# A change to a kernel

A Trainium2 kernel in Tile. Each change is traced through the code before it is run; then its result is given, and at the end why.

## The inputs

From the reference program:

~~~python
D_MODEL = 1024
BATCH = 1
SEQ = 512
DEPTH = 1
CHUNK = 64
GDN_HEADS = 4
GDN_DK = 128
GDN_DV = 128
CONV_W = 4
GLA_HEADS = 4
GLA_DK = 64
GLA_DV = 128
GLA_RANK = 16
GLA_NORMALIZER = 16.0
HGRN_HEADS = 4
HGRN_EXPAND = 128
HGRN_DV = 128
LB_FLOOR = 1e-30
N_EXPERTS = 16
N_GROUPS = 4
EXPERTS_PER_GROUP = N_EXPERTS // N_GROUPS
TOP_K = 2
D_FF = 256
ALPHA = (2.0 * DEPTH) ** 0.25
BETA = (8.0 * DEPTH) ** -0.25
LN_EPS = 1e-5
RMS_EPS = 1e-6
GDN_QK = GDN_HEADS * GDN_DK
GDN_V = GDN_HEADS * GDN_DV
GLA_QK = GLA_HEADS * GLA_DK
GLA_V = GLA_HEADS * GLA_DV
HGRN_QK = HGRN_HEADS * HGRN_EXPAND
HGRN_V = HGRN_HEADS * HGRN_DV
SPLIT_SIZES = (GDN_QK, GDN_QK, GDN_V, GDN_HEADS, GDN_HEADS, GDN_V,
               GLA_QK, GLA_QK, GLA_V, GLA_RANK, GLA_V,
               HGRN_QK, HGRN_QK, HGRN_V, HGRN_V,
               D_MODEL, D_MODEL, D_MODEL)
SPLIT_POINTS = tuple(int(v) for v in np.cumsum(SPLIT_SIZES)[:-1])
IN_WIDTH = int(sum(SPLIT_SIZES))
~~~

The reference program's inputs, by name, type and shape:

~~~text
x: float32 [1, 512, 1024]
ln0_g: float32 [1024]
ln0_b: float32 [1024]
w_in: float32 [1, 1024, 8728]
gdn_conv: float32 [1, 4, 1536]
gdn_a_log: float32 [1, 4]
gdn_dt_bias: float32 [1, 4]
gdn_norm: float32 [1, 128]
gla_w2: float32 [1, 16, 256]
gla_b2: float32 [1, 256]
gla_norm: float32 [1, 128]
hgrn_lb_logits: float32 [1, 512]
hgrn_norm: float32 [1, 128]
w_br_a: float32 [1, 512, 1024]
w_br_b: float32 [1, 512, 1024]
w_br_c: float32 [1, 512, 1024]
w_out: float32 [1, 1024, 1024]
ln1_g: float32 [1, 1024]
ln1_b: float32 [1, 1024]
w_router: float32 [1024, 16]
router_bias: float32 [16]
w_gate: float32 [1, 16, 1024, 256]
w_up: float32 [1, 16, 1024, 256]
w_down: float32 [1, 16, 256, 1024]
ln2_g: float32 [1, 1024]
ln2_b: float32 [1, 1024]
~~~

## The kernel

This version passes the check below. Parts that the changes do not touch are left out, as marked.

~~~python
import math
from collections import deque
from contextlib import ExitStack
import concourse.bass as bass
import concourse.tile as tile
from concourse import mybir
from concourse._compat import with_exitstack
F32 = mybir.dt.float32
F32R = mybir.dt.float32r
BF = mybir.dt.bfloat16
I32 = mybir.dt.int32
U8 = mybir.dt.uint8
AF = mybir.ActivationFunctionType
ALU = mybir.AluOpType
PSUM = bass.MemoryType.PSUM
DRAM = bass.MemoryType.DRAM
P = 128
T = 512
NT = T // P
D = 1024
KD = D // P
H = 4
ALPHA = 2.0 ** 0.25
LN_EPS = 1e-5
RMS_EPS = 1e-6
LB_FLOOR = 1e-30
AQ, AK, AV, ABT, ADT, AG = 0, 512, 1024, 1536, 1540, 1544
BQ, BK, BV, BLR, BG = 2056, 2312, 2568, 3080, 3096
CQ, CF, CI, CG = 3608, 4120, 4632, 5144
MA, MB, MC = 5656, 6680, 7704
INW = 8728
# ... lines 32 to 37 left out
):
    nc = tc.nc
    V, S, G, TE = nc.vector, nc.scalar, nc.gpsimd, nc.tensor
    def dram(a, off, ap):
        return bass.AP(tensor=a.tensor, offset=a.offset + off, ap=ap)
    scrp = ctx.enter_context(tc.tile_pool(name="scrp", bufs=1))
    const = ctx.enter_context(tc.tile_pool(name="const", bufs=1))
    sm = ctx.enter_context(tc.tile_pool(name="sm", bufs=2))
    dr = ctx.enter_context(tc.tile_pool(name="dr", bufs=1, space=DRAM))
    tiles, owner = {}, {}
    freed = {F32: deque(), F32R: deque()}
    class Pages:
        def __init__(self, name, n, dt, side="left"):
            self.ctx, self.dt = ExitStack(), dt
            pool = self.ctx.enter_context(tc.tile_pool(name=name, bufs=1, side=side, reuse_waits="tile"))
# ... lines 53 to 68 left out
    def new(shape, dt=F32, last=False, long=False, at=None):
        f = freed[dt]
        i = f[-1] if last else next(i for i in f if i[0] == (at or i[0]) and not (long and i[0] in ("fy", "fo")))
        f.remove(i)
        a = view(i, shape, dt)
        owner[id(a)] = (i, dt, a)
        return a
    def drop(*aps):
        for a in aps:
            i, dt, _ = owner.pop(id(a))
            freed[dt].append(i)
    class Ring:
        def __init__(self, n, dt=F32, last=False):
            self.pages = [new((P, D), dt, last=last) for _ in range(n)]
# ... lines 83 to 87 left out
        def drop(self):
            drop(*self.pages)
    pp = ctx.enter_context(tc.tile_pool(name="pp", bufs=4, space=PSUM))
    pm = ctx.enter_context(tc.tile_pool(name="pm", bufs=4, space=PSUM))
# ... lines 92 to 95 left out
    def scr():
        return scrp.tile([P, T], F32, name="scr", tag="scr", bufs=4)
# ... lines 98 to 100 left out
    ctx.enter_context(tc.tile_pool(name="pad", bufs=1, side="right")).tile([P, 120], F32, name="pad")
    rh = Pages("rh", 8, F32R, side="right")
    stp = [new((P, 4, 2, P)) for _ in range(2)]
    def flat(a):
        return a.rearrange("p a b -> p (a b)")
    def pin(ins):
        return tc.keep_in_program_order(ins)
    class Pinned:
        def __init__(self, eng):
            self.eng = eng
        def __getattr__(self, name):
            f = getattr(self.eng, name)
            return lambda *a, **k: pin(f(*a, **k))
    def pst(pool, shape=(P, T)):
        return pool.tile(list(shape), F32, name="ps")
    xv = x.rearrange("b (n p) d -> (b n) p d", p=P)
    if True:
        vrow = new((P, P))
        nc.scalar.dma_start(vrow[0:8], dram(ln0_g, 0, [[P, 8], [1, P]]))
        nc.scalar.dma_start(vrow[8:16], dram(ln0_b, 0, [[P, 8], [1, P]]))
        nc.scalar.dma_start(vrow[16:64], dram(gdn_conv, 0, [[P, 48], [1, P]]))
# ... lines 122 to 128 stand in the diff
        G.affine_select(out=ident, in_=ident, pattern=[[-1, P]], compare_op=ALU.not_equal,
                        fill=1.0, base=0, channel_multiplier=1)
        def cols(a, n, name):
            t = const.tile([P, n], F32, name=name)
            with tc.issue_after(started.ins):
                nc.scalar.dma_start(t, dram(a, 0, [[1, P], [P, n]]))
            return t
        def rsqrt(src, n, eps, scale, nm="rs", V=V):
            a = sm.tile([P, 4, n], F32, name=nm, bufs=2)
            r = sm.tile([P, n], F32, name=nm + "o", bufs=3)
            v, y, t = a[:, 0], a[:, 1], a[:, 2]
            V.tensor_scalar(v, src, scale, eps, op0=ALU.mult, op1=ALU.add)
            V.tensor_scalar(y.bitcast(I32), v.bitcast(I32), 1, None, op0=ALU.logical_shift_right)
            V.tensor_scalar(y.bitcast(I32), y.bitcast(I32), -1.0, float(0x5f3759df), op0=ALU.mult, op1=ALU.add)
            V.tensor_scalar(v, v, -0.5, None, op0=ALU.mult)
            for i in range(3):
                o = r if i == 2 else y
                if n == 1:
                    V.tensor_scalar(t, y, y, v, op0=ALU.mult, op1=ALU.mult)
                else:
                    V.tensor_mul(t, y, y)
                    V.tensor_mul(t, t, v)
                V.scalar_tensor_tensor(o, t, 1.5, y, op0=ALU.add, op1=ALU.mult)
# ... lines 152 to 213 stand in the diff
            hk, lk = hT[0][k // 2][:, k % 2], hT[1][k // 2][:, k % 2]
            started = X.activation(hf, pk[k], AF.Identity, bias=b0[:, k:k + 1], scale=g0[:, k:k + 1])
            if k % 3 < 2:
                W.tensor_copy(hk, hf)
# ... lines 218 to 226 stand in the diff
        G.affine_select(out=U, in_=ones, pattern=[[1, P]], compare_op=ALU.is_ge,
                        fill=0.0, base=0, channel_multiplier=-1)
        masks = new((P, 8, P))
        LS = masks[:, 7]
        G.affine_select(out=LS, in_=ones, pattern=[[-1, P]], compare_op=ALU.is_gt,
                        fill=0.0, base=0, channel_multiplier=1)
        lmask, cmask = {}, {}
        behind = G.tensor_copy(nr0[:, NT - 1, 4:5], hT[1][KD // 2 - 1][:, 1, 0:1].bitcast(F32))
        with tc.issue_after(behind.ins):
            for si, s in enumerate((2, 4, 8, 16, 32, 64, 128)):
# ... lines 237 to 240 left out
                G.affine_select(out=v, in_=v, pattern=[[-s, P // s], [0, hf]], compare_op=ALU.is_ge,
                                fill=0.0, base=0, channel_multiplier=1)
                G.affine_select(out=v, in_=v, pattern=[[s, P // s], [0, hf]], compare_op=ALU.is_ge,
                                fill=0.0, base=hf - 1, channel_multiplier=-1)
                lmask[s] = lm
            for s in lmask:
                cm = const.tile([P, 64], U8, name=f"cm{s}")
# ... lines 248 to 251 left out
            for u in range(0, P, 32):
                b = slice(u, u + 32)
                G.tensor_copy(cmk[b, 0], ident[b, b])
                G.tensor_copy(cmk[b, 1:6], masks[b, 0:5, b])
    drop(*xt, vrow)
    def split(src, h=None, l=None, pinned=False, V=V):
        shp = list(src.shape)
        a = whs(shp, F32R) if h is None else h
        b = wls(shp, F32R) if l is None else l
        S.copy(a, src)
        i = V.tensor_sub(b, src, a.bitcast(F32))
        if pinned:
            pin(i)
        return a, b
    def w_half(a, row, col, stride):
        raw = raws((P, 4, 256))
        nc.sync.dma_start(raw, dram(a, row * stride + col, [[stride, P], [stride * P, 4], [1, 256]]))
        with tc.issue_after(started.ins):
            return split(raw)
    def mm3(ps, w, h, k0, k1, start=True, stop=True):
        for k in range(k0, k1):
            TE.matmul(ps, w(0, k), h(0, k), start=start and k == k0, stop=False)
            TE.matmul(ps, w(0, k), h(1, k), start=False, stop=False)
            last = TE.matmul(ps, w(1, k), h(0, k), start=False, stop=stop and k == k1 - 1)
        return last
    def pairs(t, sl=slice(0, T)):
# ... lines 278 to 289 stand in the diff
                yield
    def tm_steps(col, consume):
        ps = [pst(pp), pst(pp)]
        for u in range(2):
            w = w_half(w_in, 512 * u, col, INW)
            for n in range(NT):
                mm3(ps[n // 2][:, (n % 2) * 256:(n % 2) * 256 + 256], pairs(hT, slice(n * P, (n + 1) * P)),
                    seg(w, slice(0, 256)), 4 * u, 4 * u + 4, u == 0 and n % 2 == 0, u == 1 and n % 2 == 1)
                if u and n % 2:
                    for i in (n - 1, n):
                        consume(i, ps[i // 2][:, (i % 2) * 256:(i % 2) * 256 + 256])
                yield
    def proj_cm(col, consume):
        for _ in cm_steps(col, consume):
            pass
    class Filler:
        def __init__(self):
            self.q, self.begun = deque(), None
        def add(self, steps):
            self.q.append(steps)
            return steps
        def __call__(self, n, spare=0):
            while n and self.q:
                if self.q[0] is not self.begun and len(freed[F32]) < spare:
                    return
                self.begun = self.q[0]
                try:
                    next(self.q[0])
                    n -= 1
                except StopIteration:
                    self.q.popleft()
        def until(self, steps):
            while steps in self.q:
                self(1)
    fill = Filler()
# ... lines 325 to 331 stand in the diff
        else:
            with tc.issue_after(act[0].ins):
                i = f()
        act[0] = i
        return i
    def exp_ln():
        after(lambda: S.preload_act_table_set("natural_log_exp_and_others"))
    def sigm(dst, src):
        V.tensor_scalar(dst, src, -1.0, 88.0, op0=ALU.mult, op1=ALU.min)
        S.activation(dst, dst, AF.Exp)
        S.activation(dst, dst, AF.Ln, bias=1.0)
        S.activation(dst, dst, AF.Exp, scale=-1.0)
    def conv_to(dst, base, table):
        def f(c, ps):
            y = scr()
            j0 = base + c
            S.activation(y, ps, AF.Copy, scale=convw[:, 3, j0:j0 + 1])
            for j in (2, 1, 0):
                sh = 3 - j
                V.scalar_tensor_tensor(y[:, sh:], ps[:, :T - sh], convw[:, j, j0:j0 + 1],
                                       y[:, sh:], op0=ALU.mult, op1=ALU.add)
            if table:
                after(lambda: S.activation(dst[:, c], y, AF.Silu))
            else:
                sigm(dst[:, c], y)
                V.tensor_mul(dst[:, c], dst[:, c], y)
        return f
# ... lines 359 to 436 stand in the diff
            return sm.tile([P, n], F32, name="sa" + nm)
        def four(f):
            for q in range(NL // 4):
                f(slice(4 * q, 4 * q + 4), [(c, 4 * q + c, slice(c * P, (c + 1) * P)) for c in range(4)])
        gsel = new((P, NL, P))
        gated = G.tensor_mul(gsel, bcol(gd, NL), brow(LS, NL))
        dec = new((P, NL, P))
        def f(qs, cs):
            ps = pst(pm)
            for c, i, sl in cs:
                TE.matmul(ps[:, sl], gsel[:, i], U, start=True, stop=True)
            after(lambda: S.activation(flat(dec[:, qs]), ps, AF.Exp))
            G.tensor_mul(dec[:, qs], dec[:, qs], brow(U, 4))
# ... lines 450 to 457 stand in the diff
                ps = pst(pm)
                for c, i, sl in cs:
                    TE.transpose(ps[:, sl], src[:, i], ident)
                if ss is not None:
                    for c, i, sl in cs:
                        sq = sm.tile([P, P], F32, name="sq", tag="sq", bufs=2)
                        S.activation(sq, ps[:, sl], AF.Square, accum_out=ss[:, i:i + 1])
                if dst is not None:
# ... lines 466 to 487 stand in the diff
                    TE.matmul(ps[:, sl], kb[:, i], rhs[:, i], start=True, stop=True)
                for c, i, sl in cs:
# ... lines 490 to 499 stand in the diff
        Mc, Ec, Dc, Gc = (cp[:, j] for j in range(4))
        mc = new((P, 4, NL, 32))
        for u in B32:
            EN.tensor_copy(Mc[u], Mt[u, :, u])
        mk = lambda j: cmk[:, j][:, None, :].to_broadcast([P, NL, 32])
        with tc.issue_after(gated.ins):
            G.memset(Gc, 0.0)
        V.tensor_mul(Ec, Mc, mk(1))
# ... lines 508 to 511 left out
        for li, s in enumerate((4, 8, 16, 32)):
# ... lines 513 to 518 left out
            ps = pst(pm, (P, NL, 16))
            tiny(ps, mc[:, li], hv(Dc)[:, :, :, 0])
            S.copy(hv(Gc)[:, :, :, 0], half(ps))
            fill(3, 8)
            ps = pst(pm, (P, NL, 16))
# ... lines 524 to 527 left out
            fill(3, 8)
            yield
        E, Gl, Dm = (new((P, NL, P)) for _ in range(3))
        with tc.issue_after(gated.ins):
# ... lines 532 to 534 left out
        for s in (64, 128):
            def blocks(qs, cs):
                hf = s // 2
                bl = [(slice(u, u + hf), slice(u + hf, u + s)) for u in range(0, P, s)]
                ps = pst(pm, (P, 4, hf))
                for c, i, sl in cs:
                    for u, v in bl:
                        TE.matmul(ps[v, c], Mt[u, i, v], Dc[u, i] if s == 64 else Dm[u, i, u], start=True, stop=True)
                for u, v in bl:
                    S.copy(Gl[v, qs, u], ps[v])
                fill(3, 8)
                ps = pst(pm, (P, 4, hf))
                for c, i, sl in cs:
                    for u, v in bl:
                        TE.matmul(ps[u, c], Gl[v, i, u], E[v, i, v], start=True, stop=True)
                for u, v in bl:
                    V.tensor_scalar(E[u, qs, v], ps[u], -1.0, None, op0=ALU.mult)
                if s < P:
                    ps = pst(pm, (P, 4, s))
                    for c, i, sl in cs:
                        TE.transpose(ps[:s, c], E[:s, i, :s], ident[:s, :s])
                    S.copy(Dm[:s, qs, :s], ps[:s])
# ... lines 557 to 562 stand in the diff
            V.tensor_mul(Es[:, qs], E[:, qs], bcol(ne[:, qs], 4))
            ps = pst(pm)
            for c, i, sl in cs:
                TE.matmul(ps[:, sl], ktok[:, i], Es[:, i], start=True, stop=True)
            S.copy(flat(WT[:, qs]), ps)
        four(f)
        drop(Es)
        G.tensor_mul(ktok, ktok, bcol(ksc, NL))
        yield
        oA = new((P, NL, P), long=True)
        St = None
        W2 = 2 * P
        hs = [(h, slice(h * P, (h + 1) * P)) for h in range(2)]
        for n in range(NT):
            psz = pst(pm)
            for h, sl in hs:
                i = h * NT + n
                TE.matmul(psz[:, sl], E[:, i], vtok[:, i], start=True, stop=n == 0)
# ... lines 581 to 583 left out
            S.copy(flat(z), psz[:, :W2])
            pso = pst(pm)
            if n:
                for h, sl in hs:
                    TE.matmul(pso[:, W2 + h * P:W2 + (h + 1) * P], qb[:, h * NT + n], St[:, h], start=True, stop=True)
            if n < NT - 1:
# ... lines 590 to 597 left out
                else:
                    S.copy(flat(Sn), psz[:, W2:])
            for h, sl in hs:
                TE.matmul(pso[:, sl], at[:, h * NT + n], z[:, h], start=True, stop=True)
            for h, sl in hs:
                i = h * NT + n
                S.activation(oA[:, i], pso[:, sl], AF.Copy, scale=qs0[:, i:i + 1])
                if n:
                    V.scalar_tensor_tensor(oA[:, i], pso[:, W2 + h * P:W2 + (h + 1) * P], qs1[:, i:i + 1],
                                           oA[:, i], op0=ALU.mult, op1=ALU.add)
            if n < NT - 1:
                St = Sn
# ... lines 610 to 629 stand in the diff
        q = new((P, 2, T))
        r.append(q)
        def query(c, ps):
            t = scr()
            sigm(t, ps)
            V.scalar_tensor_tensor(q[:, c], ps, 128.0 ** -0.5, t, op0=ALU.mult, op1=ALU.mult)
        yield from cm_steps(CQ + 256 * g, query)
    def c_forget(g, r):
        k, la = (new((P, 2, T)) for _ in range(2))
        r += [k, la]
        def forget(c, ps):
            t = [scr() for _ in range(2)]
            h = 2 * g + c
            S.activation(t[0], ps, AF.Abs)
            S.activation(t[0], t[0], AF.Exp, scale=-1.0)
            S.activation(t[0], t[0], AF.Ln, bias=1.0)
            V.scalar_tensor_tensor(t[1], ps, 0.0, t[0], op0=ALU.max, op1=ALU.add)
            V.scalar_tensor_tensor(t[0], ps, 0.0, t[0], op0=ALU.min, op1=ALU.subtract)
            S.activation(t[1], t[1], AF.Exp, scale=-1.0)
            V.tensor_scalar(k[:, c], t[1], lbt[:, 3, h:h + 1], None, op0=ALU.mult)
            V.tensor_scalar(t[1], t[0], lbt[:, 4, h:h + 1], lbt[:, 2, h:h + 1], op0=ALU.add, op1=ALU.min)
            V.tensor_scalar(t[0], t[0], lbt[:, 4, h:h + 1], lbt[:, 2, h:h + 1], op0=ALU.add, op1=ALU.max)
            V.tensor_sub(t[1], t[1], t[0])
            S.activation(t[1], t[1], AF.Exp)
            S.activation(t[1], t[1], AF.Ln, bias=1.0)
            V.tensor_add(la[:, c], t[0], t[1])
        yield from cm_steps(CF + 256 * g, forget)
    def value(col, r):
        v = new((P, NT, 256))
        r.append(v)
        yield from tm_steps(col, put_tm(v))
    def heads(vs):
        return [v[:, :, i * P:(i + 1) * P] for v in vs for i in range(2)]
    def b_proj(r):
# ... lines 664 to 675 stand in the diff
            S.activation(t[1], t[1], AF.Exp, scale=-1.0)
            S.activation(t[1], t[1], AF.Ln, bias=1.0)
            V.scalar_tensor_tensor(t[0], t[0], 0.0, t[1], op0=ALU.min, op1=ALU.subtract)
            V.tensor_scalar(la[:, g], t[0], 1.0 / 16.0, None, op0=ALU.mult)
        drop(sml)
        yield from cm_steps(BK, lambda c, ps: S.copy(k[:, c], ps))
        yield from cm_steps(BQ, lambda c, ps: S.activation(q[:, c], ps, AF.Copy, scale=64.0 ** -0.5))
    def diag(nm, q, k, la, values, pair):
        NH = 4 if pair else 2
        tl = lambda a: a.rearrange("p a (n t) -> p (a n) t", t=P)
        qb, kb, lb = tl(q), tl(k), tl(la)
        rows = (lambda h: slice(64 * (h % 2), 64 * (h % 2) + 64)) if pair else (lambda h: slice(0, P))
# ... lines 688 to 690 left out
        for a in range(2):
            kq = scr()
            V.tensor_mul(kq, k[:, a], q[:, a])
            for h in (2 * a, 2 * a + 1) if pair else (a,):
                ps = pst(pm)
                TE.matmul(ps, ones[rows(h)], kq[rows(h)], start=True, stop=True)
                V.tensor_mul(atv(h), ps.rearrange("p (a b) -> p a b", b=P), brow(ident, NT))
        R = new((P, NL, P))
# ... lines 699 to 701 left out
        if pair:
            qp = [new((P, NL, 2, 64))]
            qt = qp * 2
            G.memset(qp[0], 0.0)
        else:
            qp = [new((P, 2, NL, 64))]
            qt = [qp[0][:, i] for i in range(2)]
        es = Ring(2)
        yield
        for li, s in enumerate((2, 4, 8, 16, 32, 64, 128)):
# ... lines 712 to 714 left out
            Pv, Rv, qv, kv = sp(lb), sp(R), sp(qb), sp(kb)
            ee = es((P, 2, NL * 64))
            e = ee[:, 0].rearrange("p (b w) -> p b w", w=hf)
            S.activation(e, Pv[:, :, 1], AF.Exp)
            qd = qt[li % 2]
            if pair:
                for u in range(2):
                    r = slice(64 * u, 64 * u + 64)
                    V.tensor_mul(qd[r, :, u].rearrange("p t (b w) -> p t b w", w=hf),
                                 qb[r].rearrange("p t (b two w) -> p t b two w", two=2, w=hf)[:, :, :, 1],
                                 e[r].rearrange("p (t b) w -> p t b w", t=NL))
            else:
                V.tensor_mul(qd.rearrange("p t (b w) -> p (t b) w", w=hf), qv[:, :, 1], e)
# ... lines 728 to 747 left out
            else:
                ps = pst(pm, (P, NL, 64))
                if s > 32:
                    for u in range(0, P, s):
                        js, cs = slice(u, u + hf), slice(u // 2, u // 2 + hf)
# ... lines 753 to 769 left out
        ks = new((P, NL, P))
# ... lines 771 to 775 left out
        for st, _ in values:
            fill.until(st)
        vp = [v for _, r in values for v in r]
# ... lines 779 to 811 left out
    def later(steps, *a):
        r = []
        return fill.add(steps(*a, r)), r
    def weave(a, b=None, lead=0, more=0):
        res, live, i = [None, None], [a, b] if b else [a], 0
# ... lines 817 to 829 left out
    def gate(col, r):
        t = new((P, NT, 256), long=True)
        r.append(t)
        yield from tm_steps(col, put_tm(t))
    def finish(o, gt, ncol):
        ss = sm.tile([P, NL], F32, name="fss")
        for i in range(NL):
            sq = sm.tile([P, P], F32, name="sq", tag="sq", bufs=2)
            S.activation(sq, o[:, i], AF.Square, accum_out=ss[:, i:i + 1])
        r = rsqrt(ss, NL, RMS_EPS, 1.0 / P)
# ... lines 840 to 843 left out
        hi, lo = new((P, 2, T), F32R, at="ro"), new((P, 2, T), F32R, at="ro")
        for h in range(2):
            ps = pst(pm)
            for n in range(NT):
                TE.transpose(ps[:, n * P:(n + 1) * P], o[:, h * NT + n], ident)
            t = scr()
            S.activation(t, ps, AF.Copy, scale=ncol)
            V.tensor_copy(hi[:, h], t)
            V.tensor_sub(lo[:, h], t, hi[:, h].bitcast(F32))
        drop(o, gt)
        return hi, lo
    def branch(bi, o, gt, nrm, mcol, wb):
        ncol = cols(nrm, 1, f"nrm{bi}")
        for t in gt:
            after(lambda: S.activation(flat(t), flat(t), AF.Silu))
        r = [finish(o[g], gt[g], ncol) for g in range(2)]
        oT = ([a for a, _ in r], [b for _, b in r])
        for s in range(4):
            if bi == 0:
                y.append(new((P, 2, T)))
            wb_ = w_half(wb, 0, 256 * s, D)
            def merge(c, ps):
                sg = scr()
                S.activation(sg, ps, AF.Sigmoid)
                ps = pst(pm)
                mm3(ps, seg(wb_, slice(c * P, (c + 1) * P)), pairs(oT), 0, 4)
# ... lines 870 to 874 left out
            proj_cm(mcol + 256 * s, merge)
            if bi == 2:
                h, l = split(y[s], new((P, 2, T), F32R, at="ry"), new((P, 2, T), F32R, at="ry"))
                drop(y[s])
                yT[0].append(h)
                yT[1].append(l)
        drop(*oT[0], *oT[1])
    def ap1():
# ... lines 883 to 891 stand in the diff
    f0 = later(c_forget, 0)
    q0 = later(c_query, 0)
    vC0 = later(value, CI)
# ... lines 895 to 901 stand in the diff
        next(mA)
        fill(2, 8)
    fill.until(q0[0])
    oA1, oC0 = weave(mA, diag("C0", *q0[1], *f0[1], [vC0], False), 0, 4)
    drop(masks)
    oA = [oA0, oA1]
    fill.until(f1[0])
    fB = later(b_proj)
    vB = [later(value, BV + 256 * g) for g in range(2)]
    oC1, _ = weave(diag("C1", *q1[1], *f1[1], [vC1], False), more=4)
    oC = oC0 + oC1
    fill.until(fB[0])
    gC = [later(gate, CG + 256 * g) for g in range(2)]
    gB = [later(gate, BG + 256 * g) for g in range(2)]
    oB, _ = weave(diag("B", *fB[1], vB, True), more=4)
    for st, _ in gC + gB:
        fill.until(st)
    gA, gC, gB = ([t for _, r in g for t in r] for g in (gA, gC, gB))
    drop(*stp)
# ... lines 921 to 924 left out
    branch(0, oA, gA, gdn_norm, MA, w_br_a)
    y2d = dr.tile([2 * T, D], F32, name="y2d")
    zero = new((P, D))
    G.memset(zero, 0.0)
    for n in range(NT):
        nc.scalar.dma_start(y2d[T + n * P:T + (n + 1) * P], zero)
    drop(zero)
    branch(1, oC, gC, hgrn_norm, MC, w_br_c)
    g1, b1 = cols(ln1_g, KD, "g1"), cols(ln1_b, KD, "b1")
# ... lines 934 to 936 left out
    h1d = dr.tile([T, D], F32, name="h1d")
    wr = scr()[:, :KD * E].rearrange("p (k e) -> p k e", e=E)
    nc.scalar.dma_start(wr, dram(w_router, 0, [[E, P], [E * P, KD], [1, E]]))
    gwr = const.tile([P, KD, E], F32, name="gwr")
    V.tensor_mul(gwr, wr, g1[:, :, None].to_broadcast([P, KD, E]))
    V.tensor_mul(wr, wr, b1[:, :, None].to_broadcast([P, KD, E]))
    kw = sm.tile([P, 2, E], F32, name="kw")
    for i, a in enumerate((gwr, wr)):
        V.tensor_reduce(kw[:, i], a.rearrange("p k e -> p e k"), axis=mybir.AxisListType.X, op=ALU.add)
    ps = pst(pm)
    TE.matmul(ps[:, :2 * E], ones, flat(kw), start=True, stop=True)
    gb = const.tile([P, 2, E], F32, name="gb")
    V.tensor_copy(flat(gb), ps[:, :2 * E])
    sgw, bwr = gb[:, 0], gb[:, 1]
    rb = bcast(router_bias, E, "rb")
    SUb = const.tile([P, P], BF, name="SUb")
    pin(V.tensor_sub(SUb, U, ident))
    pj = const.tile([P, 1], I32, name="pj")
    G.iota(pj, pattern=[[0, 1]], base=0, channel_multiplier=1)
    fi = sm.tile([P, P], I32, name="fi", tag="sq", bufs=2)
    G.iota(fi, pattern=[[1, P]], base=0, channel_multiplier=0)
    slot = const.tile([P, P], F32, name="slot")
# ... lines 959 to 983 left out
    def wo_unit(ch, u, *hl):
        raw = raws((P, 2, T))
# ... lines 986 to 988 left out
    G.tensor_scalar(b0r, b0r, ALPHA, None, op0=ALU.mult)
# ... lines 990 to 994 left out
        V.scalar_tensor_tensor(t, t, ALPHA, g0r, op0=ALU.mult, op1=ALU.mult)
# ... lines 996 to 1000 left out
    raws = Ring(4)
    for t in (whs, wls):
        t.i += 1
    def ln1(n):
        t = ah[n]
        st = sm.tile([P, 2, 6], F32, name="bst1", bufs=4)
        mv = sm.tile([P, 4], F32, name="mv1", bufs=4)
        m, nm = mv[:, 0:1], mv[:, 2:3]
        l16 = U[:E] if n % 2 else ga.rearrange("p a h n -> p (a h n)")[:E]
        r = []
        W = Pinned(V) if n == NT - 1 else V
        def half(c, psw):
            cs = slice(c * T, (c + 1) * T)
# ... lines 1014 to 1035 left out
        def scores():
            if n < NT - 1:
                TE.transpose(psl[0][:, n * E:(n + 1) * E], l16, ident[:E, :E])
            W.bn_aggr(mv[:, 0:2], flat(st))
            W.tensor_scalar(nm, m, -1.0, None, op0=ALU.mult)
            if n == NT - 1:
                S.activation(t[:, 256:], t[:, 256:], AF.Identity, bias=nm)
                G.tensor_mul(t[:, 256:], t[:, 256:], g1r[:, 256:])
                W.scalar_tensor_tensor(t[:, :256], t[:, :256], m, g1r[:, :256], op0=ALU.subtract, op1=ALU.mult)
            r.append(rsqrt(mv[:, 1:2], 1, LN_EPS, 1.0, nm="rs1", V=W))
            W.tensor_mul(mv[:, 3:4], nm, r[0])
            lg = sm.tile([P, 3, E], F32, name="lg", tag="lg", bufs=2)
            W.scalar_tensor_tensor(lg[:, 0], sgw, mv[:, 3:4], bwr, op0=ALU.mult, op1=ALU.add)
            nl = 2 if n == NT - 1 else 1
            for c in range(nl):
                W.scalar_tensor_tensor(lg[:, c + 1], psl[c][:, n * E:(n + 1) * E], r[0], lg[:, c], op0=ALU.mult, op1=ALU.add)
            act[0] = S.activation(sco[:, n], lg[:, nl], AF.Sigmoid)
            if n == NT - 1:
                W.scalar_tensor_tensor(t[:, :256], t[:, :256], r[0], b1r[:, :256], op0=ALU.mult, op1=ALU.add)
# ... lines 1055 to 1067 left out
    def choose(n0, n1, V):
# ... lines 1069 to 1102 left out
        later = rc[:, n0:n1, :, 2].rearrange("p m (g e) -> p m g e", e=4)
# ... lines 1104 to 1118 left out
        ps = pst(pm)
# ... lines 1120 to 1129 left out
    psw = [pst(pp) for _ in range(NT)]
# ... lines 1131 to 1139 left out
    TE = Pinned(nc.tensor)
    for n in range(NT):
        ps = pst(pp)
# ... lines 1143 to 1154 left out
    for _ in lns[3][1](1):
        pass
    TE = nc.tensor
    half, logits, scores, rows = lns[3]
# ... lines 1159 to 1168 left out
    xTs, whs, wls = Ring(4, F32R), Ring(3, F32R), Ring(3, F32R)
# ... lines 1170 to 1172 left out
    raws = Ring(len(freed[F32]))
# ... lines 1174 to 1176 left out
    def slots(es, pv, cv, gi, si, wi, mid=None, V=V):
        m = len(es)
        ps, psw = pst(pm), pst(pm)
# ... lines 1180 to 1209 left out
    def weights(e):
        r = []
        for u in range(6):
            raw = raws((P, 2, T))
# ... lines 1214 to 1220 left out
    def ex_in(xg):
        xT = [xTs((P, KD, P), F32R), xTs((P, KD, P), F32R)]
        for q in range(2):
# ... lines 1224 to 1226 left out
            qs = slice(4 * q, 4 * q + 4)
# ... lines 1228 to 1230 left out
    def ex_up(xT, raw, pinned=False, e=0):
        ps = pst(pp)
# ... lines 1233 to 1236 left out
    def ex_down(ps, raw, wcol, sidx_col, m=2 * T, e=0):
# ... lines 1238 to 1240 left out
        ps = pst(pm)
# ... lines 1242 to 1248 left out
        ps = [pst(pp), pst(pp)]
# ... lines 1250 to 1276 left out
    ps = pst(pp)
# ... lines 1278 to 1284 left out
        ps = ex_up(xT, wts, pinned=e == 0, e=e)
# ... lines 1286 to 1336 left out
    W = Pinned(V)
# ... lines 1338 to 1342 left out
        W.scalar_tensor_tensor(t, t, 1.0, y2[n], op0=ALU.mult, op1=ALU.add, accum_out=su[:, 0, n:n + 1])
# ... lines 1344 to 1357 left out
    def store(n, cs=slice(0, D)):
# ... lines 1359 to 1389 left out
def kernel(**inputs):
# ... lines 1391 to 1397 left out
    for name in _INS:
        a = _np.ascontiguousarray(inputs[name])
        arrays[f"in_{name}_dram"] = a
        args.append(nc.dram_tensor(f"in_{name}_dram", a.shape, _mybir.dt.from_np(a.dtype), kind="ExternalInput").ap())
    for i, (shape, dtype) in enumerate(_OUTS):
        dt = _mybir.dt.from_np(_np.dtype(dtype))
        args.append(nc.dram_tensor(f"out_{i}_dram", shape, dt, kind="ExternalOutput").ap())
# ... lines 1405 to 1408 left out
~~~

## The check

Each version is built for the chip and then run in the instruction-level simulator with its race detector on. The run must end, and the outputs must be finite and agree with the reference within bounds. A version can fail by a data race, a semaphore race, a deadlock, NaN or inf, wrong values, a read of memory that it has not written, or a refusal by the build. The simulator fills memory that was never written with NaN and refuses most reads of bytes that still belong to an earlier tile. Tile gives a tile its slot at its first write; tiles of one tag take their slots in the order in which the code first writes them, while other ready work may be reordered; a deadlock over slots is found when the kernel is built.

## Change 1, to the kernel above

~~~diff
--- before.py
+++ after.py
@@ -122,7 +122,7 @@
         xt = []
         for n in range(NT):
             t = new((P, D))
-            nc.sync.dma_start(t, xv[n])
+            pin(nc.sync.dma_start(t, xv[n]))
             xt.append(t)
         ident = const.tile([P, P], F32, name="ident")
         G.memset(ident, 0.0)
@@ -152,62 +152,80 @@
             return r
         raws, whs, wls = Ring(3), Ring(3, F32R), Ring(3, F32R)
         S.preload_act_table_set("natural_log_exp_and_others")
-        W, X, TP = Pinned(V), Pinned(S), Pinned(TE)
+        W, X, TP, GP, Y = (Pinned(e) for e in (V, S, TE, G, nc.sync))
         onb = const.tile([P, P], BF, name="onb")
         W.memset(onb, 1.0)
         eps0 = sm.tile([P, 1], F32, name="eps0", bufs=1)
         W.memset(eps0, LN_EPS)
-        def warm(ps, n):
+        LW = 280
+        k3 = [(j, list(range(3 * j, min(3 * j + 3, KD)))) for j in range(3)]
+        lead = []
+        for j, ks in k3:
+            raw = raws((P, 3, 288))
+            for c, col, w in ((0, BLR, 16), (16, ABT, 264)):
+                Y.dma_start(raw[:, :len(ks), c:c + w],
+                            dram(w_in, 3 * j * P * INW + col, [[INW, P], [INW * P, len(ks)], [1, w]]))
+            lead.append([t[:, :len(ks), :LW] for t in (raw, whs((P, 3, 288), F32R), wls((P, 3, 288), F32R))])
+        alog, dtb = (const.tile([P, H], F32, name=nm) for nm in ("alog", "dtb"))
+        for t, a in ((alog, gdn_a_log), (dtb, gdn_dt_bias)):
+            Y.dma_start(t, dram(a, 0, [[0, P], [1, H]]))
+        lbt = const.tile([P, 6, H], F32, name="lbt")
+        Y.dma_start(lbt[:, 0], dram(hgrn_lb_logits, 0, [[1, P], [P, H]]))
+        def warm(n):
             for _ in range(n):
-                TP.matmul(ps.rearrange("p (a b) -> p a b", b=P), onb, onb[:, None, :].to_broadcast([P, NT, P]),
+                TP.matmul(psw.rearrange("p (a b) -> p a b", b=P), onb, onb[:, None, :].to_broadcast([P, NT, P]),
                           start=True, stop=True)
-        psw = pst(pm)
-        warm(psw, 20)
-        ps = pst(pm)
+        psw, ps = pst(pm), pst(pm)
+        warm(8)
         TP.transpose(ps[:, :64], vrow[0:64], ident[0:64, 0:64])
+        warm(16)
         vcol = const.tile([P, 64], F32, name="vcol")
-        X.copy(vcol, ps[:, :64])
         g0, b0 = vcol[:, 0:8], vcol[:, 8:16]
         convw = vcol[:, 16:64].rearrange("p (t c) -> p t c", c=12)
         mr0 = const.tile([P, NT, 2], F32, name="mr0")
         st0 = sm.tile([P, NT, 2, 6], F32, name="bst0", tag="lg", bufs=2)
-        nr0 = sm.tile([P, NT, 16], F32, name="nr0", bufs=1)
+        nr0 = sm.tile([P, NT, 24], F32, name="nr0", bufs=1)
         pk = [pst(pp) for _ in range(4)] + [pst(pm) for _ in range(4)]
-        SPLIT = 640
+        part = lambda n: (mr0[:, n, 0:1], mr0[:, n, 1:2], *(nr0[:, n, i:i + 1] for i in range(4)))
         def stats0(n):
+            m, v, y, h, t, nr = part(n)
             for i in range(2):
                 W.bn_stats(st0[:, n, i], xt[n][:, i * 512:(i + 1) * 512])
             W.bn_aggr(mr0[:, n], flat(st0[:, n]))
-            m, v, (y, h, nm) = mr0[:, n, 0:1], mr0[:, n, 1:2], (nr0[:, n, i:i + 1] for i in range(3))
+            GP.tensor_scalar(h, v, -0.5, -0.5 * LN_EPS, op0=ALU.mult, op1=ALU.add)
+        def root0(n):
+            m, v, y, h, t, nr = part(n)
             X.activation(y, v, AF.Ln, bias=eps0)
             X.activation(y, y, AF.Exp, scale=-0.5)
-            W.tensor_scalar(h, v, -0.5, -0.5 * LN_EPS, op0=ALU.mult, op1=ALU.add)
-        def norm0(n):
-            m, r, (y, h, nm) = mr0[:, n, 0:1], mr0[:, n, 1:2], (nr0[:, n, i:i + 1] for i in range(3))
-            t, nr = nr0[:, n, 3:4], nr0[:, n, 2:3]
-            W.tensor_scalar(t, y, y, h, op0=ALU.mult, op1=ALU.mult)
-            W.scalar_tensor_tensor(r, t, 1.5, y, op0=ALU.add, op1=ALU.mult)
-            c = SPLIT if n == NT - 1 else 256
-            W.scalar_tensor_tensor(nr, m, -1.0, r, op0=ALU.mult, op1=ALU.mult)
-            W.tensor_scalar(xt[n][:, :c], xt[n][:, :c], m, r, op0=ALU.subtract, op1=ALU.mult)
-            X.activation(xt[n][:, c:], xt[n][:, c:], AF.Identity, bias=nr, scale=r)
-            for k in range(KD):
+            GP.tensor_scalar(t, y, y, h, op0=ALU.mult, op1=ALU.mult)
+            GP.tensor_scalar(v, t, 1.5, y, op0=ALU.add, op1=ALU.mult)
+            if n < 2:
+                GP.tensor_scalar(nr, m, -1.0, v, op0=ALU.mult, op1=ALU.mult)
+        def norm0(n, eng, c0=0, c1=D):
+            m, r, y, h, t, nr = part(n)
+            cs = slice(c0, c1)
+            if eng is X:
+                X.activation(xt[n][:, cs], xt[n][:, cs], AF.Identity, bias=nr, scale=r)
+            else:
+                W.tensor_scalar(xt[n][:, cs], xt[n][:, cs], m, r, op0=ALU.subtract, op1=ALU.mult)
+            for k in range(c0 // P, c1 // P):
                 TP.transpose(pk[k][:, n * P:(n + 1) * P], xt[n][:, k * P:(k + 1) * P], ident)
-        wp = []
-        for u in range(2):
-            raw = raws((P, 4, 256))
-            nc.sync.dma_start(raw, dram(w_in, 512 * u * INW + AK, [[INW, P], [INW * P, 4], [1, 256]]))
-            wp.append((raw, whs((P, 4, 256)), wls((P, 4, 256))))
-        stats0(0)
-        stats0(1)
-        norm0(0)
-        stats0(2)
-        norm0(1)
-        stats0(3)
-        norm0(2)
-        X.copy(wp[0][1], wp[0][0])
-        norm0(3)
-        W.tensor_sub(wp[0][2], wp[0][0], wp[0][1].bitcast(F32))
+        for n in range(NT):
+            stats0(n)
+        root0(0)
+        root0(1)
+        norm0(0, X)
+        warm(3)
+        root0(2)
+        X.copy(vcol, ps[:, :64])
+        norm0(1, X, 0, T)
+        root0(3)
+        norm0(1, X, T)
+        norm0(2, W)
+        X.copy(lead[0][1], lead[0][0])
+        norm0(3, W, 0, T)
+        norm0(3, W, T)
+        W.tensor_sub(lead[0][2], lead[0][0], lead[0][1].bitcast(F32))
         hT = [[new((P, 2, T), F32R, at="rh") for k in range(KD // 2)] for b in range(2)]
         for k in range(KD):
             hf = scr()
@@ -218,9 +236,10 @@
             else:
                 started = X.activation(hk, pk[k], AF.Identity, bias=b0[:, k:k + 1], scale=g0[:, k:k + 1])
             split0 = W.tensor_sub(lk, hf, hk.bitcast(F32))
-            if k == 2:
-                X.copy(wp[1][1], wp[1][0])
-                W.tensor_sub(wp[1][2], wp[1][0], wp[1][1].bitcast(F32))
+            if k in (1, 4):
+                raw, h, l = lead[1 + k // 4]
+                X.copy(h, raw)
+                W.tensor_sub(l, raw, h.bitcast(F32))
         ones = const.tile([P, P], F32, name="ones")
         G.memset(ones, 1.0)
         U = const.tile([P, P], F32, name="U")
@@ -278,12 +297,12 @@
         return lambda b, k: t[b][k // 2][:, k % 2, sl]
     def seg(w, sl):
         return lambda b, k: w[b][:, k % 4, sl]
-    def cm_steps(col, consume, by_k=False):
+    def cm_steps(col, consume):
         ps = [pst(pp), pst(pp)]
         for u in range(2):
-            w = wp[u][1:] if by_k else w_half(w_in, 512 * u, col, INW)
+            w = w_half(w_in, 512 * u, col, INW)
             ck = [(c, k) for c in range(2) for k in (4 * u, 4 * u + 2)]
-            for c, k in sorted(ck, key=lambda a: a[1]) if by_k else ck:
+            for c, k in ck:
                 mm3(ps[c], seg(w, slice(c * P, (c + 1) * P)), pairs(hT), k, k + 2, k == 0, k == 6)
                 if k == 6:
                     consume(c, ps[c])
@@ -325,7 +344,7 @@
     NL = 2 * NT
     bcol = lambda a, n, m=P: a[:, :, None].to_broadcast([P, n, m])
     brow = lambda a, n: a[:, None, :].to_broadcast([P, n, a.shape[1]])
-    act = [None]
+    act = [started]
     def after(f):
         if act[0] is None:
             i = f()
@@ -359,78 +378,78 @@
     def a_proj(g, col, base, table, r):
         t = new((P, 2, T))
         r.append(t)
-        yield from cm_steps(col + 256 * g, conv_to(t, base + 2 * g, table), g == 0 and col == AK)
+        yield from cm_steps(col + 256 * g, conv_to(t, base + 2 * g, table))
     A_COLS = (AK, 4), (AQ, 0), (AV, 8)
     akqv = [[], []]
-    for cb in A_COLS:
-        for _ in a_proj(0, *cb, True, akqv[0]):
-            pass
-    sw = raws((P, KD, 48))
-    G.memset(sw, 0.0)
-    nc.scalar.dma_start(sw[:, :, 0:8], dram(w_in, ABT, [[INW, P], [INW * P, KD], [1, 8]]))
-    nc.scalar.dma_start(sw[:, :, 32:48], dram(w_in, BLR, [[INW, P], [INW * P, KD], [1, 16]]))
-    swh = whs((P, KD, 48), F32R)
-    swl = wls((P, KD, 48), F32R)
-    V.tensor_copy(swh, sw)
-    V.tensor_sub(swl, sw, swh.bitcast(F32))
-    ps = pst(pp)
-    mm3(ps[:48], lambda b, k: (swh, swl)[b][:, k], pairs(hT), 0, KD)
+    gA0 = new((P, NT, 256), long=True)
     sml = new((P, D))
-    small = sml[0:48, 0:T]
-    V.tensor_copy(small, ps[:48])
-    psb = pst(pm)
+    small = sml[0:16, 0:T]
+    bl = sml[:, 768:768 + NT * 24].rearrange("p (n c) -> p n c", c=24)
+    ps = [pst(pp) for _ in range(NT)]
+    for k in range(KD):
+        for n in range(NT):
+            ns = slice(n * P, (n + 1) * P)
+            mm3(ps[n][:, :LW], pairs(hT, ns), lambda b, k: lead[k // 3][1 + b][:, k % 3], k, k + 1, k == 0, k == KD - 1)
     for n in range(NT):
-        TE.transpose(psb[:, n * 8:(n + 1) * 8], small[0:8, n * P:(n + 1) * P], ident[0:8, 0:8])
-    bd = const.tile([P, NT, 8], F32, name="bd")
-    V.tensor_copy(bd.rearrange("p n c -> p (n c)"), psb[:, :NT * 8])
+        V.tensor_copy(bl[:, n], ps[n][:, 0:24])
+    for n in range(NT):
+        S.copy(gA0[:, n], ps[n][:, 24:LW])
     def bcast(a, n, name):
         t = const.tile([P, n], F32, name=name)
         with tc.issue_after(started.ins):
             nc.scalar.dma_start(t, dram(a, 0, [[0, P], [1, n]]))
         return t
-    alog = bcast(gdn_a_log, H, "alog")
-    dtb = bcast(gdn_dt_bias, H, "dtb")
     ga = const.tile([P, 8, H, NT], F32, name="ga")
     beta = const.tile([P, H * NT], F32, name="beta")
     gdec = const.tile([P, H * NT], F32, name="gdec")
-    xb = bd.rearrange("p n c -> p c n")[:, 0:4]
-    xd = bd.rearrange("p n c -> p c n")[:, 4:8]
+    xb = bl.rearrange("p n c -> p c n")[:, 16:20]
+    xd = bl.rearrange("p n c -> p c n")[:, 20:24]
     hb = lambda a: a[:, :, None].to_broadcast([P, H, NT])
     f2 = lambda a: a.rearrange("p h n -> p (h n)")
-    exp_ln()
     V.tensor_scalar(ga[:, 0], xb, 0.0, None, op0=ALU.min)
-    S.activation(ga[:, 1], xb, AF.Abs)
-    S.activation(ga[:, 1], ga[:, 1], AF.Exp, scale=-1.0)
-    S.activation(ga[:, 0], ga[:, 0], AF.Exp)
+    after(lambda: S.activation(ga[:, 1], xb, AF.Abs))
+    after(lambda: S.activation(ga[:, 1], ga[:, 1], AF.Exp, scale=-1.0))
+    after(lambda: S.activation(ga[:, 0], ga[:, 0], AF.Exp))
     V.tensor_scalar(ga[:, 1], ga[:, 1], 1.0, None, op0=ALU.add)
     V.reciprocal(ga[:, 1], ga[:, 1])
     V.tensor_mul(beta, f2(ga[:, 0]), f2(ga[:, 1]))
-    S.activation(alog, alog, AF.Exp)
+    after(lambda: S.activation(alog, alog, AF.Exp))
     V.tensor_add(ga[:, 2], xd, hb(dtb))
-    S.activation(ga[:, 3], ga[:, 2], AF.Abs)
-    S.activation(ga[:, 3], ga[:, 3], AF.Exp, scale=-1.0)
+    after(lambda: S.activation(ga[:, 3], ga[:, 2], AF.Abs))
+    after(lambda: S.activation(ga[:, 3], ga[:, 3], AF.Exp, scale=-1.0))
     V.tensor_scalar(ga[:, 4], ga[:, 3], 1.0, None, op0=ALU.add)
     V.tensor_scalar(ga[:, 5], ga[:, 4], -1.0, None, op0=ALU.add)
     V.tensor_sub(ga[:, 5], ga[:, 3], ga[:, 5])
     V.reciprocal(ga[:, 6], ga[:, 4])
     V.tensor_mul(ga[:, 5], ga[:, 5], ga[:, 6])
-    S.activation(ga[:, 4], ga[:, 4], AF.Ln)
+    after(lambda: S.activation(ga[:, 4], ga[:, 4], AF.Ln))
     V.tensor_add(ga[:, 5], ga[:, 5], ga[:, 4])
     V.scalar_tensor_tensor(ga[:, 5], ga[:, 2], 0.0, ga[:, 5], op0=ALU.max, op1=ALU.add)
     V.tensor_mul(ga[:, 6], ga[:, 5], hb(alog))
     V.tensor_scalar(gdec, f2(ga[:, 6]), -1.0, None, op0=ALU.mult)
+    with tc.issue_after(split0.ins):
+        V.tensor_sub(lbt[:, 1], lbt[:, 0], lbt[:, 0])
+    after(lambda: S.activation(lbt[:, 1], lbt[:, 1], AF.Exp))
+    V.reciprocal(lbt[:, 2], lbt[:, 1])
+    V.tensor_mul(lbt[:, 1], lbt[:, 1], lbt[:, 2])
+    V.tensor_sub(lbt[:, 1], lbt[:, 1], lbt[:, 1])
+    V.tensor_scalar(lbt[:, 1], lbt[:, 1], 0.0, 1.0, op0=ALU.max, op1=ALU.min)
+    V.tensor_scalar(lbt[:, 2], lbt[:, 1], LB_FLOOR, 2.0 ** 60, op0=ALU.max, op1=ALU.mult)
+    after(lambda: S.activation(lbt[:, 2], lbt[:, 2], AF.Ln))
+    V.tensor_scalar(lbt[:, 2], lbt[:, 2], -60.0 * math.log(2.0), None, op0=ALU.add)
+    V.tensor_scalar(lbt[:, 3], lbt[:, 1], -1.0, 1.0, op0=ALU.mult, op1=ALU.add)
+    after(lambda: S.activation(lbt[:, 4], lbt[:, 3], AF.Ln))
     ecum = const.tile([P, H * NT], F32, name="ecum")
     elast = const.tile([P, H * NT], F32, name="elast")
     nec = const.tile([P, H * NT], F32, name="nec")
     ps = pst(pm)
     TE.matmul(ps[:, 0:16], U, gdec, start=True, stop=True)
     TE.matmul(ps[:, 16:32], ones, gdec, start=True, stop=True)
-    S.activation(ecum, ps[:, 0:16], AF.Exp)
-    S.activation(elast, ps[:, 16:32], AF.Exp)
+    after(lambda: S.activation(ecum, ps[:, 0:16], AF.Exp))
+    after(lambda: S.activation(elast, ps[:, 16:32], AF.Exp))
     V.tensor_scalar(nec, ecum, -1.0, None, op0=ALU.mult)
-    def mixer_a(g):
-        kp, qp, vp = akqv[g]
-        kb, qb, vb = (t.rearrange("p h (n t) -> p (h n) t", t=P) for t in akqv[g])
+    def mixer_a(g, wait=()):
+        by_tile = lambda t: t.rearrange("p h (n t) -> p (h n) t", t=P)
         gs = slice(NL * g, NL * g + NL)
         gd, bt, ec, el, ne = (a[:, gs] for a in (gdec, beta, ecum, elast, nec))
         def st(nm, n=NL):
@@ -450,8 +469,9 @@
         four(f)
         drop(gsel)
         yield
+        kp = akqv[g][0]
+        kb = by_tile(kp)
         ktok = new((P, NL, P))
-        vtok = new((P, NL, P))
         ssk, ssq, bpr, rin, qs0, qs1 = (st(n) for n in ("ssk", "ssq", "bpr", "rin", "qs0", "qs1"))
         def tok(src, ss, dst):
             def f(qs, cs):
@@ -466,22 +486,14 @@
                     dst(qs, ps)
             four(f)
         tok(kb, ssk, lambda qs, ps: S.copy(flat(ktok[:, qs]), ps))
-        tok(qb, ssq, None)
         yield
         rk = rsqrt(ssk, NL, RMS_EPS, 1.0)
-        rq = rsqrt(ssq, NL, RMS_EPS, 1.0)
         V.scalar_tensor_tensor(rin, ssk, RMS_EPS, rk, op0=ALU.add, op1=ALU.mult)
         V.tensor_mul(bpr, rk, rk)
         V.tensor_mul(bpr, bpr, bt)
-        V.tensor_scalar(qs0, rq, 128.0 ** -0.5, None, op0=ALU.mult)
-        V.tensor_mul(qs1, qs0, ec)
-        tok(vb, None, lambda qs, ps: V.tensor_mul(vtok[:, qs], ps.rearrange("p (a b) -> p a b", b=P),
-                                                  bcol(rin[:, qs], 4)))
-        drop(vp)
-        yield
-        Mt = new((P, NL, P))
-        at = new((P, NL, P))
-        for dst, rhs in ((Mt, kb), (at, qb)):
+        ksc = st("ksc")
+        V.tensor_mul(ksc, dec[:, :, P - 1], bpr)
+        def scores(dst, rhs):
             def f(qs, cs):
                 ps = pst(pm)
                 for c, i, sl in cs:
@@ -490,10 +502,32 @@
                     V.scalar_tensor_tensor(dst[:, i], ps[:, sl], bpr[:, i:i + 1], dec[:, i],
                                            op0=ALU.mult, op1=ALU.mult)
             four(f)
+        Mt = new((P, NL, P))
+        scores(Mt, kb)
+        yield
+        qv = []
+        def queries():
+            for j in wait:
+                fill.until(j)
+            qp, vp = akqv[g][1:]
+            qb, vb = by_tile(qp), by_tile(vp)
+            tok(qb, ssq, None)
+            rq = rsqrt(ssq, NL, RMS_EPS, 1.0)
+            V.tensor_scalar(qs0, rq, 128.0 ** -0.5, None, op0=ALU.mult)
+            V.tensor_mul(qs1, qs0, ec)
             yield
-        ksc = st("ksc")
-        V.tensor_mul(ksc, dec[:, :, P - 1], bpr)
-        drop(dec, kp)
+            vtok = new((P, NL, P))
+            tok(vb, None, lambda qs, ps: V.tensor_mul(vtok[:, qs], ps.rearrange("p (a b) -> p a b", b=P),
+                                                      bcol(rin[:, qs], 4)))
+            drop(vp)
+            yield
+            at = new((P, NL, P))
+            scores(at, qb)
+            drop(dec, kp)
+            qv.extend((qp, qb, vtok, at))
+            yield
+        if not wait:
+            yield from queries()
         EN = G if g == 0 else V
         B32 = [slice(32 * u, 32 * u + 32) for u in range(4)]
         cp = new((P, 4, NL, 32))
@@ -557,6 +591,9 @@
             four(blocks)
             yield
         drop(Mt, Dm, Gl, cp, mc)
+        if wait:
+            yield from queries()
+        qp, qb, vtok, at = qv
         WT = new((P, NL, P))
         Es = new((P, NL, P))
         def f(qs, cs):
@@ -610,20 +647,6 @@
             yield
         drop(ktok, vtok, at, E, WT, qp)
         yield oA
-    lbt = const.tile([P, 6, H], F32, name="lbt")
-    with tc.issue_after(started.ins):
-        nc.scalar.dma_start(lbt[:, 0], dram(hgrn_lb_logits, 0, [[1, P], [P, H]]))
-    pin(V.tensor_sub(lbt[:, 1], lbt[:, 0], lbt[:, 0]))
-    S.activation(lbt[:, 1], lbt[:, 1], AF.Exp)
-    V.reciprocal(lbt[:, 2], lbt[:, 1])
-    V.tensor_mul(lbt[:, 1], lbt[:, 1], lbt[:, 2])
-    V.tensor_sub(lbt[:, 1], lbt[:, 1], lbt[:, 1])
-    V.tensor_scalar(lbt[:, 1], lbt[:, 1], 0.0, 1.0, op0=ALU.max, op1=ALU.min)
-    V.tensor_scalar(lbt[:, 2], lbt[:, 1], LB_FLOOR, 2.0 ** 60, op0=ALU.max, op1=ALU.mult)
-    S.activation(lbt[:, 2], lbt[:, 2], AF.Ln)
-    V.tensor_scalar(lbt[:, 2], lbt[:, 2], -60.0 * math.log(2.0), None, op0=ALU.add)
-    V.tensor_scalar(lbt[:, 3], lbt[:, 1], -1.0, 1.0, op0=ALU.mult, op1=ALU.add)
-    S.activation(lbt[:, 4], lbt[:, 3], AF.Ln)
     def put_tm(dst):
         return lambda n, ps: S.copy(dst[:, n], ps)
     def c_query(g, r):
@@ -664,12 +687,16 @@
         q, k, la = (new((P, 2, T)) for _ in range(3))
         r += [q, k, la]
         b2 = cols(gla_b2, 2, "b2")
-        w2 = sml[0:48, T:T + 256]
+        w2 = sml[0:16, T:T + 256]
         with tc.issue_after(started.ins):
-            nc.scalar.dma_start(w2[32:48], dram(gla_w2, 0, [[256, 16], [1, 256]]))
+            nc.scalar.dma_start(w2, dram(gla_w2, 0, [[256, 16], [1, 256]]))
+        ps = pst(pm)
+        for n in range(NT):
+            TE.transpose(ps[0:16, n * P:(n + 1) * P], bl[:, n, 0:16], ident)
+        V.tensor_copy(small, ps[0:16])
         for g in range(2):
             ps = pst(pm)
-            TE.matmul(ps, w2[32:48, g * P:(g + 1) * P], small[32:48], start=True, stop=True)
+            TE.matmul(ps, w2[:, g * P:(g + 1) * P], small, start=True, stop=True)
             t = [scr() for _ in range(2)]
             S.activation(t[0], ps, AF.Identity, bias=b2[:, g:g + 1])
             S.activation(t[1], t[0], AF.Abs)
@@ -883,9 +910,13 @@
         for cb in A_COLS:
             fill.add(a_proj(1, *cb, True, akqv[1]))
         return fill.q[-1]
+    qv = []
+    m0 = mixer_a(0, qv)
+    next(m0)
+    for _ in a_proj(0, *A_COLS[0], True, akqv[0]):
+        pass
+    qv += [fill.add(a_proj(0, *cb, True, akqv[0])) for cb in A_COLS[1:]]
     a1 = ap1()
-    m0 = mixer_a(0)
-    next(m0)
     oA0, _ = weave(m0, more=2)
     fill.until(a1)
     exp_ln()
@@ -895,7 +926,7 @@
     q1 = later(c_query, 1)
     f1 = later(c_forget, 1)
     vC1 = later(value, CI + 256)
-    gA = [later(gate, AG + 256 * g) for g in range(2)]
+    gA = [(None, [gA0]), later(gate, AG + 256)]
     mA = mixer_a(1)
     next(mA)
     for _ in range(8):
~~~

### Trace

1. The hunks in order.
- Line 122: the four `xt` loads are pinned.
- Line 152: `GP` and `Y` are added. Three `lead` units [P,3,288] are taken from `raws`, `whs` and `wls`. `alog`, `dtb` and `lbt[:, 0]` are loaded early. `psw` and `ps` are allocated together, and the `vcol` copy moves later. `nr0` widens to 24. The small arithmetic on the statistics (`h`, `t`, the Newton step, `nr`) moves to GpSimd, and `norm0` takes column ranges.
- Line 218: `lead[1]` and `lead[2]` are split at k = 1 and 4.
- Line 278: `by_k` is removed.
- Line 325: `act` starts at `started`.
- Line 359: a token-major lead matmul fills four `pp` tiles; `gA0`, `bl` and `small` are new or reshaped; the `lbt` chain moves here; `exp_ln()` is removed.
- Lines 450 to 557: `mixer_a` defers q and v to `queries()`.
- Line 610: the old `lbt` block is removed.
- Line 664: `w2` and `small` move to partitions 0:16, and `small` is fed by transposes of `bl`.
- Lines 883 and 895: the projection order changes and `gA` takes `gA0`.

2. Do the lead loads cover what is read? `k3` gives ks = [0,1,2], [3,4,5], [6,7]. Destination columns 0:16 come from BLR and 16:280 from ABT, so 0:280 is written, and `LW` = 280 limits every view. ABT + 264 = 1800: beta 1536:1540, dt 1540:1544, gate 1544:1800 = AG to AG+256. The row offset `3 * j * P * INW` starts at rows 0, 384, 768, and j = 2 ends at row 1023. A unit holds 864 elements of a 1024-element page. The three `raws` calls take three different pages of `Ring(3)`.

3. Do the consumers agree with that layout? `ps[n]` columns 0:16 are the low-rank input, 16:20 beta, 20:24 dt, 24:280 the gate. `xb` = 16:20, `xd` = 20:24 and `gA0[:, n]` = 24:280, which is 256 wide. In `mm3`, `w` = `pairs(hT, ns)` is the stationary [128,128] and `h` = `lead[k // 3][1 + b][:, k % 3]`, giving hi·hi, hi·lo, lo·hi. Each n has its own bank and 280 ≤ 512. `start` holds only on the first matmul of k = 0. The split at k = 1 takes `lead[1]` and at k = 4 `lead[2]`; `lead[0]` is split before the loop.

4. Can the `pm` slots be served? `pm` has `bufs=4` under the one tag "ps". First writes in code order: `psw` (`warm(8)`), `ps` (the `vrow` transpose), then `pk[4]` to `pk[7]`. That is six tiles for four slots. `pk[4]` and `pk[5]` take the two free slots. `pk[6]` needs a release, and `pk[7]` needs a second one. The `pk` tiles are read only in the k loop, after all transposes, so both releases must come from `psw` and `ps`.

5. The pinned order on TensorE. `TP` pins every matmul of `warm` and every transpose of `norm0`. The code order is `warm(8)`, the `vrow` transpose, `warm(16)`, then `norm0(0, X)` with c0 = 0, c1 = D:
`for k in range(c0 // P, c1 // P):` runs k = 0..7 and first writes `pk[0]` to `pk[7]`.
The next line is `warm(3)`, which writes `psw` again through `TP.matmul(psw.rearrange(...`.
The release of `psw` depends on all its accessors, so it follows `warm(3)`. In the passing version `warm(psw, 20)` ended before any `pk` write.

6. The release of `ps`. Its last accessor is `X.copy(vcol, ps[:, :64])`, pinned on ScalarE after `root0(2)`. Its ScalarE predecessors are `root0(0)`, `root0(1)`, the activation of `norm0(0, X)` and `root0(2)`. They depend on VectorE statistics and the GpSimd chain, and none depends on a `pk` transpose. If pinning orders each engine separately, `ps` is released and `pk[6]` gets its slot. If pinning chained across engines, the copy would also follow `warm(3)`, and `pk[6]` would block as well.

7. The slot for `pk[7]`. With `ps` released, the four slots hold `psw`, `pk[4]`, `pk[5]` and `pk[6]`.
- `psw` is released after `warm(3)`, which is pinned behind the transpose into `pk[7]` of `norm0(0, X)`.
- `pk[4]` is released after `X.activation(hf, pk[k], ...)` at k = 4. That reads all T columns and needs the transposes of n = 1, 2, 3, which are pinned behind `warm(3)` and so behind the `pk[7]` transpose.
- `pk[5]` and `pk[6]` are held in the same way.
The transpose into `pk[7]` waits for a slot that only instructions pinned after it can free. The body of `tc.keep_in_program_order` is not printed, but the name and its use on `TP` state program order among the pinned instructions. This is a cycle over slots, and it is found at build.

8. The GpSimd chain. `h` = −0.5·v − 0.5·eps is written in `stats0` before `root0` overwrites `v` with the Newton step (t + 1.5)·y. `Ln` reads `v` before that write through the dependency on `y`. `nr` is written for n < 2, and only `norm0(0, X)` and `norm0(1, X, ...)` read it. All operands are SBUF fp32, so the lack of a GpSimd PSUM port does not bite. `nr0[:, NT - 1, 4:5]` remains separate from columns 0:4. The ranges (0, T) and (T, D) give k = 0..3 and 4..7.

9. `sml` regions: `small` takes 0:512, `w2` 512:768 on partitions 0:16, and `bl` 768:864, all disjoint. The transposes write `ps[0:16, n*P:(n+1)*P]` for four n, and `V.tensor_copy(small, ps[0:16])` reads exactly those. `drop(sml)` comes after the matmuls.

10. Two engines on a lead bank. VectorE reads `ps[n][:, 0:24]` and ScalarE reads `ps[n][:, 24:LW]`. The Trainium skill, "PSUM — Partial Sum Buffer", states that two readers on one bank and quadrant collide. Both accesses lie within one tile, where Tile serializes same-bank pairs of engines.

11. `mixer_a(0, qv)`. The first `next(m0)` stops at the yield after `drop(gsel)`, before `akqv[0][0]` is read. The K projection then fills that entry. `qv +=` extends the list that `wait` refers to, so `if wait:` is true later and `fill.until(j)` completes Q and V before `akqv[g][1:]`. The inner `qv = []` is a local name. `dec` and `kp` stay allocated longer for g = 0. The page counts are left out, so no sum can be formed.

12. The removed `exp_ln()` follows the preload of the same set at line 154, and the `after` chain keeps these activations ahead of the first `Silu`. `gA` yields `gA0` and the second gate; `fill.until` on `gA` entries, if any, stands in omitted lines.

13. Weighing. The values, shapes and moved reads close. The slot cycle of steps 4 to 7 holds on every schedule and arises in the first stage of the kernel. A shortage of pages during tracing could come earlier but cannot be shown from the printed lines. The forecast is a deadlock reported at build: the `pk[7]` transpose waits on the slot of `psw`, held by `warm(3)`.

Verdict before the run: it deadlocks (chance of passing: 8 in 100).

### Result

The version deadlocked.

~~~text
DeadlockException: Deadlock detected!
Tile ps_205 (needed by I-240, InstMatmult from kernel.py::113) is waiting for a slot of tag 'ps' (without tag= or offset=, a tile's tag is its name) of pool 'pm' (bufs=4); all of that tag's slots are held by ps_167, ps_202, ps_203, ps_204.
If the tiles on a line above must be live at the same time, raise bufs= for their tag or give some of them another tag.
  line 1436, in kernel: with _tile.TileContext(nc) as tc:
~~~

## Trying a fix

Steps 4 to 7 found it: `ps_205` is `pk[7]`, `ps_167` is `psw`, and `ps_202` to `ps_204` are `pk[4]` to `pk[6]`. The third `warm` call needs a target other than `psw`; columns of `pk[0]` not yet transposed keep those matmuls and add no tile.

~~~diff
--- before.py
+++ after.py
@@ -172,12 +172,12 @@
         lbt = const.tile([P, 6, H], F32, name="lbt")
         Y.dma_start(lbt[:, 0], dram(hgrn_lb_logits, 0, [[1, P], [P, H]]))
-        def warm(n):
+        def warm(n, dst, m=NT):
             for _ in range(n):
-                TP.matmul(psw.rearrange("p (a b) -> p a b", b=P), onb, onb[:, None, :].to_broadcast([P, NT, P]),
+                TP.matmul(dst.rearrange("p (a b) -> p a b", b=P), onb, onb[:, None, :].to_broadcast([P, m, P]),
                           start=True, stop=True)
         psw, ps = pst(pm), pst(pm)
-        warm(8)
+        warm(8, psw)
         TP.transpose(ps[:, :64], vrow[0:64], ident[0:64, 0:64])
-        warm(16)
+        warm(16, psw)
         vcol = const.tile([P, 64], F32, name="vcol")
         g0, b0 = vcol[:, 0:8], vcol[:, 8:16]
@@ -216,5 +216,5 @@
         root0(1)
         norm0(0, X)
-        warm(3)
+        warm(3, pk[0][:, P:], NT - 1)
         root0(2)
         X.copy(vcol, ps[:, :64])
~~~

With `warm(16, psw)` its last access, `psw` frees a slot for `pk[7]`. The three matmuls fill columns 128:512 of `pk[0]`, spare column 0:128, and are overwritten by the transposes for n = 1 to 3 in TensorE order. The new risk is a transpose that accumulates, unlikely since banks are reused for transposes elsewhere. The deadlock came on leaving the context, so page allocation during tracing sufficed; a later slot cycle or wrong values could still be hidden. Chance of passing: 82 in 100.

The patched version passed the check.

The pass confirms that `pk[6]` and `pk[7]` can both be served once `warm(16, psw)` is the last access to `psw`, and that the transposes leave right values in `pk[0]` after the warm-up writes; the patched version was not run on a chip. The patch cures the fault: all three late matmuls stay in their place, each 384 columns wide where the change had 512, and nothing else of the change is altered. The unwritten columns of another `pk` tile would serve too, by the code.

## Why change 1 failed

A tile waits for a slot of its tag until a holder's last access is done. That a tile takes its slot at its first write comes from the check's description, and that it waits while all of its tag's slots are held from the build message; `TP` adds the fixed TensorE order. The earlier kernel also put six tiles on the four slots of `pm`, but `warm(psw, 20)` and `X.copy(vcol, ps[:, :64])` came before any `pk` write, so both older tiles could be released.

On a chip. The build stops while the instructions are being ordered, so no program exists and nothing reaches a chip.

The trace in hindsight. Step 7 decided it, on the count of step 4 and the pinned order of step 5; these three hold.

The first run settles the doubt of step 6: the holders are one older tile and three consecutive ones, so `ps` was released and `pk[6]` was served. That the deadlock was raised on leaving the context settles step 13's doubt about pages: tracing had reached the end. Step 7 rested on the unprinted body of `tc.keep_in_program_order`, and the run bears out its reading.

The patched version alters only `warm` and its calls. The lines of steps 2, 3 and 8 to 12 stayed as the change wrote them, and that version passed.

To carry over. When a change adds a late access to a tile, such as a pinned warm-up matmul on a PSUM tile, count the tiles of that tag against `bufs` at each first write. Where no slot is free, check that at least one holder can finish its last access without waiting for the write that needs the slot, whether through pinned order or through data.
